# A change to a kernel

A Trainium2 kernel in raw Bass. Each change is traced through the code before it is run; then its result is given, and at the end why.

## The inputs

From the reference program:

~~~python
D_MODEL = 1024
BATCH = 1
SEQ = 256
DEPTH = 2
CHUNK = 64
N_MIXERS = 2
N_SSM_LAYERS = (DEPTH + N_MIXERS - 1) // N_MIXERS
N_ATTN_LAYERS = DEPTH // N_MIXERS
SSM_GROUP = 16
SSM_GROUPS = D_MODEL // SSM_GROUP
SSM_STATE = 64
DT_MIN = 1e-3
DT_MAX = 1e-1
DIFF_HEAD_DIM = 64
DIFF_HEADS = D_MODEL // (2 * DIFF_HEAD_DIM)
V_HEAD_DIM = 2 * DIFF_HEAD_DIM
ROPE_THETA = 10000.0
Q_BLOCK = 128
N_EXPERT_GROUPS = 4
EXPERTS_PER_GROUP = 8
TOP_K = 2
D_EXPERT = D_MODEL // 4
EPS = 1e-6
kernel_name = "hybrid_s5_diffattn_hiermoe_stream"
_drawn_inputs = setup_inputs
def setup_inputs(seed: int = 0) -> dict:
    key = jax.random.key(seed)
    ks = jax.random.split(key, 32)
    f32 = jnp.float32
    def nrm(k, shape, scale):
        return jax.random.normal(k, shape, f32) * scale
    NA, NB, L = N_SSM_LAYERS, N_ATTN_LAYERS, DEPTH
    G, P, HG = SSM_GROUPS, SSM_STATE, SSM_GROUP
    NG, NE, F = N_EXPERT_GROUPS, EXPERTS_PER_GROUP, D_EXPERT
    D = D_MODEL
    n_idx = jnp.arange(P, dtype=f32)
    return {
        'x': nrm(ks[0], (BATCH, SEQ, D), 1.0),
        'norm_mix_g': 1.0 + nrm(ks[1], (L, D), 0.02),
        'norm_ffn_g': 1.0 + nrm(ks[2], (L, D), 0.02),
        'final_norm_g': 1.0 + nrm(ks[3], (D,), 0.02),
        'ssm_w_in': nrm(ks[4], (NA, D, D), D ** -0.5),
        'ssm_lam_re': -0.5 + nrm(ks[5], (NA, G, P), 0.01),
        'ssm_lam_im': math.pi * n_idx + nrm(ks[6], (NA, G, P), 0.01),
        'ssm_log_dt': jax.random.uniform(ks[7], (NA, G), f32, math.log(DT_MIN), math.log(DT_MAX)),
        'ssm_b_re': nrm(ks[8], (NA, G, P, HG), (0.5 / HG) ** 0.5),
        'ssm_b_im': nrm(ks[9], (NA, G, P, HG), (0.5 / HG) ** 0.5),
        'ssm_c_re': nrm(ks[10], (NA, G, HG, P), (0.5 / P) ** 0.5),
        'ssm_c_im': nrm(ks[11], (NA, G, HG, P), (0.5 / P) ** 0.5),
        'ssm_d': nrm(ks[12], (NA, D), 1.0),
        'ssm_w_glu': nrm(ks[13], (NA, D, 2 * D), D ** -0.5),
        'attn_w_qkv': nrm(ks[14], (NB, D, 3 * D), D ** -0.5),
        'attn_lambda_q1': nrm(ks[15], (NB, DIFF_HEAD_DIM), 0.1),
        'attn_lambda_k1': nrm(ks[16], (NB, DIFF_HEAD_DIM), 0.1),
        'attn_lambda_q2': nrm(ks[17], (NB, DIFF_HEAD_DIM), 0.1),
        'attn_lambda_k2': nrm(ks[18], (NB, DIFF_HEAD_DIM), 0.1),
        'attn_subln_g': 1.0 + nrm(ks[19], (NB, V_HEAD_DIM), 0.02),
        'attn_w_o': nrm(ks[20], (NB, D, D), D ** -0.5),
        'moe_w_router_group': nrm(ks[21], (L, D, NG), D ** -0.5),
        'moe_b_router_group': nrm(ks[22], (L, NG), 0.01),
        'moe_w_router_expert': nrm(ks[23], (L, D, NG, NE), D ** -0.5),
        'moe_b_router_expert': nrm(ks[24], (L, NG, NE), 0.01),
        'moe_w_gate': nrm(ks[25], (L, NG, NE, D, F), D ** -0.5),
        'moe_w_up': nrm(ks[26], (L, NG, NE, D, F), D ** -0.5),
        'moe_w_down': nrm(ks[27], (L, NG, NE, F, D), F ** -0.5),
    }
def setup_inputs(seed=0):
    import zlib
    import numpy as np
    out = dict(_drawn_inputs(seed))
    spreads = {}
    factors = {'final_norm_g': 3.013, 'ssm_lam_re': 8.0, 'attn_subln_g': 3.108}
    for name, (base, spread) in spreads.items():
        noise = np.random.default_rng([zlib.crc32(name.encode()), seed]).standard_normal(out[name].shape)
        drawn = base * np.exp(spread * noise) if base else spread * noise
        out[name] = __import__('jax').numpy.asarray(drawn.astype(out[name].dtype))
    for name, factor in factors.items():
        out[name] = (out[name] * factor).astype(out[name].dtype)
    return out
~~~

## The kernel

This version passes the check below. Parts that the changes do not touch are left out, as marked.

~~~python
import math
from contextlib import ExitStack
import numpy as np
import concourse.bass as bass
from concourse import mybir
F32 = mybir.dt.float32
I32 = mybir.dt.int32
BF16 = mybir.dt.bfloat16
ALU = mybir.AluOpType
ACT = mybir.ActivationFunctionType
AX = mybir.AxisListType
P = 128
D = 1024
T = 256
TT = T // P
KD = D // P
EPS = 1e-6
SB = 4
M = T // SB
PAIRS = 32
PC = 32
OCT = 8
# ... lines 23 to 25 left out
NG, NE, FE = 4, 8, 256
E = NG * NE
QE = 4
NQ = E // QE
SLOTS = 32
MAXPASS = T // SLOTS
# ... lines 32 to 39 stand in the diff
C_BEFORE = C_ID + P
C_ONES = C_BEFORE + P
C_SLOT = C_ONES + P
C_SKIP = C_SLOT + T + SLOTS
C_ROPE = C_SKIP + PC
C_STEP = C_ROPE + TT * 4 * 32
C_UPTO = C_STEP + NQ * 7
C_TURN = C_UPTO + 9 * 8
# ... lines 48 to 54 stand in the diff
            at = next(n for n, (s, _) in enumerate(order) if s == LATE)
        slot, last = order.pop(at)
        used[slot] += 1
        plan.append((slot, last, 16 * used[slot]))
        order.append((slot, i))
    return plan
# ... lines 61 to 72 left out
    for tt in range(TT):
# ... lines 74 to 78 left out
def spread(ap, axis, n):
    a = ap.unsqueeze(axis)
    shape = list(a.shape)
    shape[axis] = n
    return a.to_broadcast(shape)
def build(nc, a, out):
    with ExitStack() as ctx:
# ... lines 86 to 88 left out
        def sem(name):
            return ctx.enter_context(nc.semaphore(name))
        ring = sb("ring", [P, UNITS, UNIT])
        x = sb("x", [P, TT, D])
        xr = sb("xr", [P, TT, KD, P])
        hT = sb("hT", [P, KD, T])
        gains = sb("gains", [P, 2, D])
        con = sb("con", [P, C_N])
        wr = sb("wr", [P, 2, KD, NG + E])
# ... lines 98 to 101 left out
        ps = ctx.enter_context(nc.psum_tensor("ps", [P, 8, 512], F32))
        ident = con[:, C_ID:C_ID + P]
        before = con[:, C_BEFORE:C_BEFORE + P]
        ones = con[:, C_ONES:C_ONES + P]
        def part(off, n):
            return work[:, off:off + n]
        Fw = part(0, 4096).rearrange("p (r c) -> p r c", r=PAIRS)
        W2 = part(4096, 8192).rearrange("p (i r c) -> p i r c", i=2, r=PAIRS)
        X = part(12288, 64 * M).rearrange("p (o i r m) -> p o i r m", o=PAIRS // OCT, i=2, r=OCT)
        o = 12288 + 64 * M
        Pw = part(o, 3 * 5 * PAIRS).rearrange("p (i j r) -> p i j r", i=3, j=5)
        o += 480
        sc2 = part(o, 64).rearrange("p (i r) -> p i r", i=2)
        o += 64
        dcol = part(o, 8)
        o += 8
        turns = part(o, 576).rearrange("p (i n r) -> p i n r", i=2, n=9)
        o += 576
        turns8 = part(o, 512).rearrange("p (i n r) -> p i n r", i=2, n=8)
        o += 512
        turns2 = part(o, 128).rearrange("p (i n r) -> p i n r", i=2, n=2)
        o += 128
        skip = part(o, 256).rearrange("p (q c) -> p q c", q=KD)
        o += 256
        drep = part(o, 128)
        o += 128
        assert o <= 18560
        U4 = gains[:].rearrange("p a n -> p (a n)").rearrange("p (r m) -> p r m", r=PAIRS)
        gT = xr[:].rearrange("p a k q -> p (a k q)").rearrange("p (c t) -> p c t", c=KD)
        pre = ring[:, 3:6, :].rearrange("p u n -> p (u n)")
        W1 = pre[:, 0:2048].rearrange("p (i r j c) -> p i r j c", i=2, r=OCT, j=SB)
        W1T = pre[:, 2048:4096].rearrange("p (i r c) -> p i r c", i=2, r=OCT)
        Bn = pre[:, 4096:5120].rearrange("p (i r c) -> p i r c", i=2, r=PAIRS)
        Bb = pre[:, 5120:6144].rearrange("p (i r c) -> p i r c", i=2, r=PAIRS)
        Cn = pre[:, 6144:7168].rearrange("p (i c s) -> p i c s", i=2, c=KD)
        Cc = pre[:, 7168:8192].rearrange("p (i r c) -> p i r c", i=2, r=PAIRS)
        Cb = pre[:, 8192:10240].rearrange("p (i r c) -> p i r c", i=2, r=PAIRS)
        t1 = pre[:, 10240:10752]
        t2 = pre[:, 10752:11264]
        table = ring[:, 2, :].rearrange("p (i r m) -> p i r m", i=2, r=PAIRS)
        lam = pre[0:32, 11264:12288].rearrange("p (n c) -> p n c", c=P)
        lam2 = work[0:32, 12352:13376].rearrange("p (n c) -> p n c", c=P)
        t3 = xr[:, 0, 0:4, :].rearrange("p k q -> p (k q)")
        t4 = xr[:, 0, 4:8, :].rearrange("p k q -> p (k q)")
        decay = ([pre[:, 6144 + 512 * n:6656 + 512 * n] for n in range(2)] +
# ... lines 147 to 152 stand in the diff
        sel = part(o, 128).bitcast(BF16).rearrange("p (a s) -> p a s", a=TT)
        o += 128
        scw = part(o, 256).rearrange("p (a s) -> p a s", a=TT)
        o += 256
        sil = part(o, 256)
        o += 256
        hid = part(o, 256)
        o += 256
        turned_both = part(o, 512)
# ... lines 162 to 164 left out
        lowest = part(o, 1024)
        o += 1024
        parts = [v.bitcast(BF16).rearrange("p (a k q) -> p a k q", a=TT, k=KD)
                 for v in (hT[:, 0:4, :].rearrange("p k t -> p (k t)"), hT[:, 4:8, :].rearrange("p k t -> p (k t)"), lowest)]
        yy = part(o, 1024)
        o += 1024
        lg = part(o, 72).rearrange("p (a n) -> p a n", a=TT)
        o += 72
        slot1 = part(o, 72).rearrange("p (a e) -> p a e", a=TT)
        o += 72
        comb = part(o, 72).rearrange("p (a e) -> p a e", a=TT)
        o += 72
        msk = part(o, 64).rearrange("p (a e) -> p a e", a=TT)
        o += 64
        rt = part(o, 512)
        o += 512
        items = part(o, 2 * ITEMS + NQ).bitcast(I32)
        o += 2 * ITEMS + NQ
        assert o <= 6112
        qk = part(0, 4096).rearrange("p (h t) -> p h t", h=16)
        vv = part(4096, 2048).rearrange("p (a n) -> p a n", a=TT)
        nat = part(6144, 1024).rearrange("p (b n) -> p b n", b=2)
        osb = [part(7168, 1024), part(6144, 1024)]
        oT = part(0, 2048).rearrange("p (k t) -> p k t", k=KD)
        rope1 = part(8192, 512)
        rope2 = part(8704, 512)
        osq2 = part(8192, 1024)
        at = part(9216, 512)
        pv_rest = part(9728, 480)
# ... lines 194 to 202 left out
        s_con, s_x, s_lam, s_bc, s_router, s_gain0, s_gain, s_att = (
            sem(n) for n in ("con_in", "x_in", "lam_in", "bc_in", "router_in", "gain0_in", "gain_in", "att_in"))
        landed = [sem(f"landed{u}") for u in range(SLOTN)]
        out_done = sem("out_done")
        dstep, pstep = sem("dve_steps"), sem("pool_steps")
        squares, var_ready, root_ready, normed = (sem(n) for n in ("squares", "var_ready", "root_ready", "normed"))
        hT_psum, hT_ready = sem("hT_psum"), sem("hT_ready")
        mixed = sem("mixed")
        dt_ready, er_ready, arg_ready, sin_ready = (sem(n) for n in ("dt_ready", "er_ready", "arg_ready", "sin_ready"))
        lam_ready, lam_psum, c_psum, c_ready = (sem(n) for n in ("lam_ready", "lam_psum", "c_psum", "c_ready"))
        cleared = sem("cleared")
        u_done, u4_ready = sem("u_done"), sem("u4_ready")
        w1_ready, w2_ready, w1_turned, w1T_ready = (sem(n) for n in ("w1_ready", "w2_ready", "w1_turned", "w1T_ready"))
        part_ready, rest_ready = sem("part_ready"), sem("rest_ready")
        k_done, k_ready, f_ready, v_done, v_ready = (sem(n) for n in ("k_done", "k_ready", "f_ready", "v_done", "v_ready"))
# ... lines 218 to 224 stand in the diff
            sem(n) for n in ("logits_done", "gate_sub", "gate_exp", "mask_ready", "pos_done", "cum_ready"))
        sel_ready, scw_ready, gathered, xg_ready = (sem(n) for n in ("sel_ready", "scw_ready", "gathered", "xg_ready"))
        gate_done, gu_done, sil_ready, hid_ready, turned = (
            sem(n) for n in ("gate_done", "gu_done", "sil_ready", "hid_ready", "turned"))
        down_done, y0_ready, y1_ready, scat0, scat1 = (
            sem(n) for n in ("down_done", "y0_ready", "y1_ready", "scat0", "scat1"))
        back_ready, x_new = sem("back_ready"), sem("x_new")
        qkv_done, qkv_kept, v_kept, qk_turned, qkT_ready = (
            sem(n) for n in ("qkv_done", "qkv_kept", "v_kept", "qk_turned", "qkT_ready"))
        lam_sum, lam_exp = sem("lam_sum"), sem("lam_exp")
        scores_done, peak_ready, exp_ready, att_ready, att_turned, attT_ready, av_done = (
            sem(n) for n in ("scores_done", "peak_ready", "exp_ready", "att_ready", "att_turned", "attT_ready", "av_done"))
        osq, ovar, oroot, o_ready, o_turned, oT_ready, wo_done = (
            sem(n) for n in ("osq", "ovar", "oroot", "o_ready", "o_turned", "oT_ready", "wo_done"))
        final_ready = sem("final_ready")
        places = [ring[:, u, :] for u in range(UNITS)] + [part(10208, UNIT), part(10208 + UNIT, UNIT), part(6112, UNIT)]
        win = [v.rearrange("p (k n) -> p k n", k=KD) for v in places]
        pairs = [v.rearrange("p (e k f) -> p e k f", e=2, k=KD) for v in places]
        downs = [v.rearrange("p (e k n) -> p e k n", e=2, k=2) for v in places]
        plan = slot_plan()
        def slot_of(i):
            return plan[i][0]
        def landing(i):
            slot, _, count = plan[i]
            return landed[slot], count
# ... lines 250 to 260 left out
        def stack(copy, half, n):
            quad, j = n // 4, n % 4
            ups = ps[:, 2 * half:2 * half + 2, :].rearrange("p b n -> p (b n)").rearrange("p (c m s) -> p c m s", c=KD // 2, s=SB)
            dst = U4[32 * j:32 * j + 32, :, :].rearrange("p (c a) m -> p c a m", a=4)[:, 4 * half:4 * half + 4, quad, :]
            return copy(dst, ups[32 * quad:32 * quad + 32, :, :, SB - 1 - j])
        def table_of(o):
            pr = slice(OCT * o, OCT * o + OCT)
# ... lines 268 to 273 left out
        def _(sp):
            sp.dma_start(x[:], a["x"].rearrange("b (a p) d -> p (b a) d", p=P)).then_inc(s_x, 16)
            sp.dma_start(con[:], a["con"]).then_inc(s_con, 16)
            def columns(i, w, c0, kp):
                u = i if i < UNITS else slot_of(i)
                src = w.rearrange("(p k) n -> p k n" if kp else "(k p) n -> p k n", k=KD)
                sp.dma_start(win[u], src[:, :, c0:c0 + 512]).then_inc(landed[u], 16)
            sp.dma_start(gains[:, 0, :], a["norm_mix_g"][0].partition_broadcast(P)).then_inc(s_gain0, 16)
            columns(0, a["ssm_w_in"][0], 0, True)
            for i, n in enumerate(("re", "im")):
                sp.dma_start(Bn[:, i, :, :], a["ssm_b_" + n][0].rearrange("(r g) p h -> (g p) r h", g=2)).then_inc(s_bc, 16)
                sp.dma_start(Cn[:, i, :, :], a["ssm_c_" + n][0].rearrange("(c g) h p -> (g h) c p", g=8)).then_inc(s_bc, 16)
            columns(1, a["ssm_w_in"][0], 512, True)
            for l in range(2):
                sp.dma_start(wr[:, l, :, 0:NG], a["moe_w_router_group"][l].rearrange("(p k) n -> p k n", k=KD)).then_inc(s_router, 16)
                sp.dma_start(wr[:, l, :, NG:], a["moe_w_router_expert"][l].rearrange("(p k) g e -> p k (g e)", k=KD)).then_inc(s_router, 16)
                sp.dma_start(rb[:, l, 0:NG], a["moe_b_router_group"][l].partition_broadcast(P)).then_inc(s_router, 16)
                sp.dma_start(rb[:, l, NG:], a["moe_b_router_expert"][l].rearrange("g e -> (g e)").partition_broadcast(P)).then_inc(s_router, 16)
            def whole(l, q, j):
                i = unit(l, q, j)
                here, _ = landing(i)
                name = ("moe_w_gate", "moe_w_up", "moe_w_down")[j // 2]
                w = a[name][l].rearrange("g e r c -> (g e) (r c)")
# ... lines 297 to 318 stand in the diff
            whole(0, 1, 0)
            whole(0, 1, 1)
            through = {}
            def freed(i):
                last = plan[i][1]
                if last is None:
                    return
                if 6 * NQ <= last < 6 * NQ + 8:
                    c = last - 6 * NQ
                    if c < 6:
                        sp.wait_ge(qkv_done, 7 + c)
                    else:
                        sp.wait_ge(wo_done, c - 3)
# ... lines 332 to 334 left out
                if (l, q) not in through:
                    sp.wait_ge(cum_ready, l + 1)
                    through[l, q] = passes_through(sp, l, q)
                if j < 2:
                    sp.wait_ge(gate_done, through[l, q])
                elif j < 4:
                    sp.wait_ge(gu_done, through[l, q])
                else:
                    sp.wait_ge(down_done, through[l, q] * 2 + 1)
            for i in range(8, 6 * NQ):
                freed(i)
                whole(0, i // 6, i % 6)
            for c in range(8):
                freed(unit(0, NQ, c))
                if c < 6:
                    columns(unit(0, NQ, c), a["attn_w_qkv"][0], 512 * c, True)
                else:
                    columns(unit(0, NQ, c), a["attn_w_o"][0], 512 * (c - 6), False)
            for i in range(6 * NQ):
                freed(unit(1, 0, i))
                if i == 8:
                    sp.wait_ge(wo_done, 4)
                whole(1, i // 6, i % 6)
            for tt in range(TT):
                sp.wait_ge(final_ready, tt + 1)
                sp.dma_start(out[0, tt * P:(tt + 1) * P, :], xr[:, tt, :, :].rearrange("p k q -> p (k q)")).then_inc(out_done, 16)
            sp.wait_ge(out_done, 32)
        @block.gpsimd
        def _(pool):
            def gain(i, src):
                pool.dma_start(gains[:, i % 2, :], src.partition_broadcast(P)).then_inc(s_gain, 16)
# ... lines 366 to 368 left out
            pool.memset(part(0, 12288), 0.0).then_inc(cleared, 1)
# ... lines 370 to 375 left out
            for v in decay:
                pool.memset(v.rearrange("p (r m) -> p r m", r=OCT)[:, :, 0:1], 0.0).then_inc(cleared, 1)
            v4 = lambda v: v.rearrange("p (r j c) -> p r j c", r=OCT, j=SB)
            v8 = lambda v: v.rearrange("p (r h l) -> p r h l", r=OCT, h=8)
            n = 0
            for o in range(PAIRS // OCT):
                pr = slice(OCT * o, OCT * o + OCT)
                pw = lambda i: spread(Pw[:, i, 1:5, pr].rearrange("p j r -> p r j"), 3, 16)
                cc = lambda i: spread(Cc[:, i, pr, :], 2, SB)
                for i in range(2):
                    pool.tensor_tensor(v4(t3), pw(0 if i == 0 else 2), cc(0), ALU.mult).then_inc(pstep, 1)
                    pool_link(pool.tensor_tensor(v4(t4), pw(1 if i == 0 else 0), cc(1), ALU.mult), n + 2)
                    for g in range(2):
                        h = slice(64 * g, 64 * g + 64)
                        dst = W2[h, i, pr, :].rearrange("p r (s c) -> p r s c", s=SB)[:, :, :, 16 * g:16 * g + 16]
                        ins = pool.tensor_tensor(dst, v4(t3)[h], v4(t4)[h], ALU.subtract)
# ... lines 392 to 405 left out
            full = hT[:].rearrange("p k t -> p (k t)").rearrange("p (n r m) -> p n r m", n=4, r=OCT)[:, :, :, 1:M]
            pool.wait_ge(u_done, 8)
            for o in range(3):
                pr = slice(OCT * o, OCT * o + OCT)
                z = X[:, o, :, :, 1:M]
                sin = table[:, 1, pr, 1:M]
                pool.wait_ge(scanned, o + 1)
                pool.tensor_tensor(full[:, 0:2], z, spread(table[:, 0, pr, 1:M], 1, 2), ALU.mult).then_inc(pstep, 1)
                pool.tensor_tensor(full[:, 2], z[:, 1], sin, ALU.mult).then_inc(pstep, 1)
                pool_link(pool.tensor_tensor(full[:, 3], z[:, 0], sin, ALU.mult), n + 3)
                pool.tensor_tensor(z[:, 0], full[:, 0], full[:, 2], ALU.subtract).then_inc(pstep, 1)
# ... lines 417 to 423 stand in the diff
                    pool.wait_ge(part_ready, 3 * l + i + 1)
                    pool.tensor_tensor(xr[:], xr[:], parts[i], ALU.subtract).then_inc(rest_ready, 1)
            split(0)
            for i, g in ((2, a["norm_mix_g"][1]), (3, a["norm_ffn_g"][1]), (4, a["final_norm_g"])):
                pool.wait_ge(s_gain, 16 * (i - 1))
                pool.wait_ge(normed, 2 * (i - 1))
                if i == 4:
                    pool.wait_ge(mixed, 8)
# ... lines 432 to 435 left out
        def _(act):
            def dma(dst, src, s):
                act.dma_start(dst, src).then_inc(s, 16)
# ... lines 439 to 442 left out
            def square(tt, src):
                act.activation(xr[:, tt, :, :].rearrange("p k q -> p (k q)"), src, ACT.Square,
                               accum_out=small[:, 8 + tt:9 + tt]).then_inc(squares, 1)
            def norm(i, added, first, both):
                if i > 0:
                    act.activation(small[:, 40:41], con[:, C_TURN:C_TURN + 1], ACT.Sqrt)
                for tt in range(TT):
                    if i in (2, 4):
                        if tt == 0:
                            act.wait_ge(scat1, first)
                        elif i == 2:
                            act.wait_ge(x_new, 1)
                        square(tt, total_S[tt])
                    else:
                        act.wait_ge(added, both if tt else first)
                        square(tt, x[:, tt, :])
                act.wait_ge(var_ready, i + 1)
                act.activation(small[:, 12:14], small[:, 10:12], ACT.Sqrt).then_inc(root_ready, 1)
                if i < 4:
                    act.wait_ge(hT_psum, i + 1)
                    for b in range(4):
                        act.copy(hT[:, 2 * b:2 * b + 2, :].rearrange("p k t -> p (k t)"),
                                 ps[:, (4 if i else 0) + b, :]).then_inc(hT_ready, 1)
            norm(0, s_x, 16, 16)
# ... lines 467 to 475 left out
            for i in range(2):
                act.copy(Cc[:, i, :, :].rearrange("p r c -> p (r c)"), ps[:, 4 + i, :]).then_inc(c_ready, 1)
            act.wait_ge(lam_psum, 8)
            for o in range(PAIRS // OCT):
                act.copy(decay[o].rearrange("p (r m) -> p r m", r=OCT)[:, :, 1:M],
                         spread(ps[:, 7, OCT * o:OCT * o + OCT], 2, M - 1)).then_inc(decay_ready, 1)
            def first(o):
                for i in range(2):
                    for g in range(2):
                        h = slice(64 * g, 64 * g + 64)
                        act.copy(W1[h, i, :, 0, 16 * g:16 * g + 16], Bb[h, i, OCT * o:OCT * o + OCT, :]).then_inc(w1_first, 1)
            def own(half):
                act.wait_ge(k_ready, half + 1)
                for j in range(SB):
                    for r in range(4):
                        kps = ps[32 * r:32 * r + 32, 6 + half, :].rearrange("p (q n) -> p q n", q=KD // 2)
                        dst = Fw[32 * j:32 * j + 32, 16 * half:16 * half + 16, :].rearrange("p (q a) n -> p q a n", a=4)
                        act.copy(dst[:, :, r, 32 * (3 - j):P], kps[:, :, 0:32 * (j + 1)]).then_inc(f_ready, 1)
            act.wait_ge(u_done, 4)
            act.wait_ge(normed, 2)
            for n in range(16):
                stack(act.copy, 0, n).then_inc(u4_ready, 1)
# ... lines 498 to 501 left out
            for n in range(16):
                stack(act.copy, 1, n).then_inc(u4_ready, 1)
            for o in range(PAIRS // OCT):
                act.wait_ge(w1_turned, o + 1)
                if o >= 1:
                    act.wait_ge(v_done, 2 * o)
                for b in (0, 2, 1, 3):
                    act.copy(W1T[:, b // 2, 4 * (b % 2):4 * (b % 2) + 4, :].rearrange("p r c -> p (r c)"),
                             ps[:, b, :]).then_inc(w1T_ready, 1)
                if o + 1 < PAIRS // OCT:
                    act.wait_ge(k_done, o + 1)
# ... lines 513 to 526 stand in the diff
                    act.wait_ge(mixed, n)
                act.activation(sig[:, 0, :], ps[:, 5 + 2 * (n % 2), :], ACT.Sigmoid).then_inc(sig_ready, 1)
            def moe(l):
                act.wait_ge(logits_turned, l + 1)
                act.copy(lgT[0:NG + E, :], ps[0:NG + E, 4, 0:T]).then_inc(logits_kept, 1)
                act.copy(parts[0], xr[:]).then_inc(part_ready, 1)
# ... lines 533 to 536 left out
                for i in range(2):
                    act.wait_ge(rest_ready, 2 * l + i + 1)
                    act.copy(parts[i + 1], xr[:]).then_inc(part_ready, 1)
                act.wait_ge(cum_ready, l + 1)
                act.wait_ge(gathered, 2 * first_item(act, l) + 2)
                act.copy(xg[:, 4:8, :].rearrange("p k s -> p (k s)"), ps[:, 5, :]).then_inc(xg_ready, 1)
                for q in range(NQ):
                    n0, passes = passes_of(act, l, q)
                    with act.Fori(0, passes) as p:
# ... lines 546 to 548 left out
                        act.activation(sil, ps[:, 6, 0:256], ACT.Silu).then_inc(sil_ready, 1)
                        act.wait_ge(turned, n + 2)
                        act.wait_ge(scat1, n + 1)
                        act.copy(turned_both, ps[:, 7, :]).then_inc(back_ready, 1)
                        act.wait_ge(gathered, 2 * n + 2 * l + 4)
                        act.copy(xg[:, 4:8, :].rearrange("p k s -> p (k s)"), ps[:, 5, :]).then_inc(xg_ready, 1)
# ... lines 555 to 561 stand in the diff
            dma(subg, a["attn_subln_g"][0].partition_broadcast(P), s_att)
            norm(2, scat1, total + 1, total + 1)
            act.wait_ge(lam_sum, 1)
            act.activation(asm[:, 2:4], asm[:, 0:2], ACT.Exp).then_inc(lam_exp, 1)
            def keep_v(tt):
                for c in range(4, 6):
                    act.wait_ge(qkv_done, 6 * tt + c + 1)
                    act.copy(vv[:, tt, 512 * c - 2048:512 * c - 1536], ps[:, c if tt == 0 else c % 2, :]).then_inc(v_kept, 1)
            def keep_qk(tt, c):
                act.wait_ge(qk_turned, 4 * tt + c + 1)
                act.copy(qk[:, 4 * c:4 * c + 4, tt * P:(tt + 1) * P],
# ... lines 573 to 586 left out
            def keep_att(g):
# ... lines 588 to 590 left out
                act.copy(atT[:, g % 2, :], ps[:, groups[g][4], :]).then_inc(attT_ready, 1)
            def keep_o(n):
                act.wait_ge(av_done, (1, 2, 4, 6)[n])
                act.copy(osb[n // 2][:, 512 * (n % 2):512 * (n % 2) + 512], ps[:, (7, 7, 6, 7)[n], :]).then_inc(osq, 1)
# ... lines 595 to 597 left out
            def keep_oT(b, c, bank):
                act.wait_ge(o_turned, 2 * b + c + 1)
                act.copy(oT[:, 4 * c:4 * c + 4, b * P:(b + 1) * P],
# ... lines 601 to 634 left out
        def _(dve):
# ... lines 636 to 641 left out
            def norm(i):
                dve.wait_ge(squares, 2 * i + 2)
                TS(small[:, 10:12], small[:, 8:10], 1.0 / D, EPS, ALU.mult, ALU.add).then_inc(var_ready, 1)
                dve.wait_ge(root_ready, i + 1)
                link(dve.reciprocal(small[:, 14:16], small[:, 12:14]))
                if i == 0:
                    dve.wait_ge(s_gain0, 16)
                else:
                    dve.wait_ge(s_gain, 16 * i)
                for tt in range(TT):
                    if i < 4:
                        STT(xr[:, tt, :, :], x[:, tt, :].rearrange("p (q k) -> p k q", k=KD), small[:, 14 + tt:15 + tt],
                            gains[:, i % 2, :].rearrange("p (q k) -> p k q", k=KD), ALU.mult, ALU.mult).then_inc(normed, 1)
                    else:
                        STT(xr[:, tt, :, :].rearrange("p k q -> p (k q)"), total_S[tt], small[:, 14 + tt:15 + tt],
                            gains[:, i % 2, :], ALU.mult, ALU.mult).then_inc(final_ready, 1)
# ... lines 658 to 792 left out
            def states(o):
                pr = slice(OCT * o, OCT * o + OCT)
                dve.wait_ge(v_done, 2 * o + 2)
                dve.wait_ge(table_ready, 4 if o >= 2 else 2)
                v = ps[:, 4:6, :].rearrange("p b n -> p (b n)").rearrange("p (r i m) -> p i r m", r=OCT, i=2)[:, :, :, 0:M - 1]
                z = X[:, o, :, :, 1:M]
                cos = spread(table[:, 0, pr, 1:M], 1, 2)
                sin = table[:, 1, pr, 1:M]
                r1, r2 = (b.rearrange("p (i r m) -> p i r m", i=2, r=OCT)[:, :, :, 1:M] for b in (rot1, rot2))
# ... lines 802 to 804 left out
                dve.sem_inc(v_ready, 1)
# ... lines 806 to 810 left out
                for i in range(2):
                    lane = X[:, o, i, :, :].rearrange("p r m -> p (r m)")
# ... lines 813 to 825 left out
                dve.sem_inc(last_state, 1)
            def skips(half):
                dve.wait_ge(k_done, 2 * half + 2)
                taps = ps[:, 6 + half, :].rearrange("p (q n) -> p q n", q=KD // 2)[:, :, 0:PC]
                TTo(taps, taps, skip[:, 4 * half:4 * half + 4, :], ALU.add).then_inc(k_ready, 1)
            tabulate(0)
            for o in range(3):
                weights(o + 1)
                if o == 0:
                    tabulate(1)
                states(o)
                if o >= 1:
# ... lines 838 to 844 stand in the diff
            def first_best(dst, v, n, best, tmp, least):
                link(RED(best, v, AX.X, ALU.max))
                link(TTo(tmp, v, spread(best, 2, n), ALU.is_equal))
                link(STT(tmp, tmp, -16.0, spread(con[:, C_SLOT:C_SLOT + n], 1, TT), ALU.mult, ALU.add))
                link(RED(least, tmp, AX.X, ALU.min))
                link(TTo(dst, tmp, spread(least, 2, n), ALU.is_equal))
            def moe(l):
# ... lines 852 to 858 left out
                link(RED(c2(0), gl, AX.X, ALU.max))
# ... lines 860 to 865 left out
                link(RED(r(64, 8), r48(192).rearrange("p a g e -> p a e g"), AX.X, ALU.add))
                link(RED(c2(0), r(64, 8), AX.X, ALU.max))
# ... lines 868 to 870 left out
                link(RED(r(80, 8), r48(192).rearrange("p a g e -> p a e g"), AX.X, ALU.add))
                dve.wait_ge(gate_exp, 2 * l + 2)
                link(RED(c2(2), r(128, 8), AX.X, ALU.add))
# ... lines 874 to 885 left out
                RED(c2(40), r(8, 4), AX.X, ALU.add)
# ... lines 887 to 889 left out
                RED(c2(2), r(64, 8), AX.X, ALU.add)
                link(RED(c2(44), r(32, 4), AX.X, ALU.add))
# ... lines 892 to 983 left out
            RED(asm[:, 0:2], rope1[:, 0:128].rearrange("p (n c) -> p n c", n=2), AX.X, ALU.add).then_inc(lam_sum, 1)
# ... lines 985 to 988 left out
            def rotate(tt, c):
# ... lines 990 to 997 left out
                src = ps[:, c if tt == 0 else c % 2, :].rearrange("p (h n) -> p h n", h=8)
                ra, rc = (v.rearrange("p (h n) -> p h n", h=8) for v in (rope1, rope2))
                TTo(ra, src, spread(cs, 1, 8), ALU.mult).then_inc(dstep, 1)
                TTo(rc[:, :, 0:32], src[:, :, 32:64], spread(sn[:, 0:32], 1, 8), ALU.mult).then_inc(dstep, 1)
# ... lines 1002 to 1044 left out
            def add_mix(n, bank):
                b, c = n // 2, n % 2
                dve.wait_ge(wo_done, n + 1)
                TTo(x[:, b, 512 * c:512 * c + 512], x[:, b, 512 * c:512 * c + 512], ps[:, bank, :], ALU.add).then_inc(mixed, 1)
# ... lines 1049 to 1076 left out
        def _(pe):
            mm = pe.matmul
# ... lines 1079 to 1089 left out
            for c in range(KD):
                if c % 4 == 0:
                    pe.wait_ge(landed[c // 4], 16)
                if c == 3:
                    pe.wait_ge(lam_ready, 1)
                    for n, row in enumerate([lam2[:, v, :] for v in (1, 2, 3, 4)] + [lam[:, v, :] for v in (5, 6)]):
                        pe.transpose(ps[:, 6, 32 * n:32 * n + 32], row, ident[0:32, 0:32]).then_inc(lam_psum, 1)
                    pe.transpose(ps[:, 7, 0:32], lam2[:, 7, :], ident[0:32, 0:32]).then_inc(lam_psum, 1)
                    pe.transpose(ps[:, 6, 192:200], drep[0:8, :], ident[0:8, 0:8]).then_inc(lam_psum, 1)
                    pe.wait_ge(s_bc, 64)
                    idg = ident.rearrange("p (r g h) -> p r g h", g=2, h=16)
                    for i in range(2):
                        for q in range(KD):
                            for g in range(2):
                                ins = mm(ps[64 * g:64 * g + 64, 4 + i, 64 * q:64 * q + 64], Cn[:, i, q, :], idg[:, :, g, :],
                                         start=True, stop=True)
                    ins.then_inc(c_psum, 1)
                for k in range(KD):
# ... lines 1108 to 1111 left out
                    ins = mm(ps[:, c // 2, 256 * (c % 2):256 * (c % 2) + 256], win[c // 4][:, k, P * (c % 4):P * (c % 4) + P],
                             hT[:, k, :], start=(k == 0), stop=(k == KD - 1))
                ins.then_inc(u_done, 1)
            def taps(o):
                pe.wait_ge(w2_ready, o + 1)
                for r in range(OCT):
                    pair = OCT * o + r
                    q = slice(32 * (pair % 4), 32 * (pair % 4) + 32)
                    at0 = P * (pair // 4 % 4)
                    for lo, hi, tap in ((0, PC, Cb), (PC, P, W2)):
                        for i in range(2):
                            ins = mm(ps[q, 6 + pair // 16, at0 + lo:at0 + hi], W1[:, i, r, 0, :], tap[:, i, pair, 0:hi - lo],
                                     start=(i == 0), stop=(i == 1))
                ins.then_inc(k_done, 1)
            for o in range(PAIRS // OCT):
# ... lines 1127 to 1133 left out
                if o == PAIRS // OCT - 1:
                    for _ in range(2):
                        mm(ps[:, 0, :], ident, con[:, 0:512], start=True, stop=True)
                for i in range(2):
                    for r in range(OCT):
                        ins = pe.transpose(ps[:, 2 * i + r // 4, P * (r % 4):P * (r % 4) + P],
                                           W1[:, i, r, :, :].rearrange("p j c -> p (j c)"), ident)
                ins.then_inc(w1_turned, 1)
                if o >= 1:
                    pe.wait_ge(v_ready, o)
                for r in range(OCT):
                    if r % 4 == 0:
                        pe.wait_ge(w1T_ready, 4 * o + 2 + r // 2)
                    for i in range(2):
                        ins = mm(ps[:, 4 + r // 4, P * (r % 4) + 64 * i:P * (r % 4) + 64 * i + 64], W1T[:, i, r, :],
# ... lines 1149 to 1182 stand in the diff
                    if k % 2 == 0:
                        pe.wait_ge(hT_ready, 8 * l + 5 + k // 2)
                    ins = mm(ps[0:NG + E, 4, 0:T], wr[:, l, k, :], hT[:, k, :], start=(k == 0), stop=(k == KD - 1))
                ins.then_inc(logits_turned, 1)
                pe.wait_ge(logits_kept, l + 1)
                for tt in range(TT):
                    ins = pe.transpose(ps[:, 5, 36 * tt:36 * tt + 36], lgT[0:NG + E, tt * P:(tt + 1) * P], ident[0:NG + E, 0:NG + E])
                ins.then_inc(logits_done, 1)
                pe.wait_ge(mask_ready, l + 1)
                mm(ps[:, 5, 128:160], before, msk[:, 0, :], start=True, stop=True)
                mm(ps[:, 5, 160:192], before, msk[:, 1, :], start=True, stop=False)
                mm(ps[:, 5, 160:192], ones, msk[:, 0, :], start=False, stop=True)
                mm(ps[:, 5, 192:224], ones, msk[:, 0, :], start=True, stop=False)
                mm(ps[:, 5, 192:224], ones, msk[:, 1, :], start=False, stop=True).then_inc(pos_done, 1)
                def gather(ks):
                    for k in ks:
                        for tt in range(TT):
                            for i in range(3):
                                ins = mm(ps[:, 4 + k // 4, P * (k % 4):P * (k % 4) + P], parts[i][:, tt, k, :], sel[:, tt, :],
# ... lines 1202 to 1209 left out
                def project_pair(q, j, done):
                    slots = wait_landed(q, j)
                    for k in range(KD):
                        for e in range(QE):
                            s = slice(32 * e, 32 * e + 32)
                            ins = mm(ps[s, 6 + j // 2, 0:256], xg[:, k, s], pairs[slots[e // 2]][:, e % 2, k, :],
                                     start=(k == 0), stop=(k == KD - 1))
                    ins.then_inc(done, 1)
                def turn_hid(n):
                    pe.wait_ge(scw_ready, 2 * n + 2 * l + 2)
                    pe.wait_ge(hid_ready, n + 2)
                    for tt in range(TT):
                        pe.transpose(ps[:, 7, 256 + P * tt:256 + P * tt + P], scw[:, tt, :], ident)
                    for k in range(2):
                        ins = pe.transpose(ps[:, 7, P * k:P * k + P], hid[:, P * k:P * k + P], ident)
# ... lines 1225 to 1228 left out
                gather(range(KD))
                for q in range(NQ):
                    n0, passes = passes_of(pe, l, q)
                    with pe.Fori(0, passes) as p:
# ... lines 1233 to 1239 left out
                        gather(range(4, KD))
                        slots = wait_landed(q, 4)
                        pe.wait_ge(back_ready, n + 1)
                        for half in range(2):
                            for k in range(2):
                                for e in range(QE):
                                    s = slice(32 * e, 32 * e + 32)
                                    ins = mm(ps[s, 6 + half, :], hidT[:, P * k + 32 * e:P * k + 32 * e + 32],
                                             downs[slots[e // 2]][:, e % 2, k, 512 * half:512 * half + 512],
                                             start=(k == 0), stop=(k == 1))
                            ins.then_inc(down_done, 1)
                        for half, (y_here, scat) in enumerate(((y0_ready, scat0), (y1_ready, scat1))):
                            pe.wait_ge(y_here, n + 1)
                            for tt in range(TT):
                                ins = mm(ps[:, 2 * tt + half, :], swT[:, P * tt:P * tt + P],
                                         yy[:, 512 * half:512 * half + 512], start=False, stop=True, skip_group_check=True)
# ... lines 1256 to 1264 stand in the diff
            turn(1)
            moe(0)
            turn(2)
            def project(tt, c):
                slot = slot_of(unit(0, NQ, c))
                pe.wait_ge(*landing(unit(0, NQ, c)))
# ... lines 1271 to 1277 left out
                for k in range(KD):
                    ins = mm(ps[:, c if tt == 0 else c % 2, :], hT[:, k, tt * P:(tt + 1) * P], win[slot][:, k, :],
                             start=(k == 0), stop=(k == KD - 1))
                ins.then_inc(qkv_done, 1)
            def turn_qk(tt, c):
# ... lines 1283 to 1286 left out
                for h in range(4):
                    ins = pe.transpose(ps[:, (6 if tt == 0 else 2) + c % 2, P * h:P * h + P], nat[:, c % 2, P * h:P * h + P], ident)
                ins.then_inc(qk_turned, 1)
            def scores(g):
# ... lines 1291 to 1295 left out
                for h in range(heads):
                    for j in range(2):
                        s = slice(64 * j, 64 * j + 64)
                        ins = mm(ps[:, sbank + j, keys * h:keys * h + keys], qk[s, h0 + h, b * P:(b + 1) * P],
                                 qk[s, 8 + h0 + h, 0:keys], start=True, stop=True)
                ins.then_inc(scores_done, 1)
            def turn_att(g):
# ... lines 1303 to 1305 left out
                for n in range(4):
                    ins = pe.transpose(ps[:, groups[g][4], P * n:P * n + P], at[:, P * n:P * n + P], ident)
# ... lines 1308 to 1329 left out
            def out_proj(n, bank):
# ... lines 1331 to 1334 left out
                if n:
                    pe.wait_ge(mixed, 4 + min(n, 2))
# ... lines 1337 to 1407 left out
~~~

## The check

Each version is built for the chip and then run in the instruction-level simulator with its race detector on. The run must end, and the outputs must be finite and agree with the reference within bounds. A version can fail by a data race, a semaphore race, a deadlock, NaN or inf, wrong values, a read of memory that it has not written, or a refusal by the build. The simulator fills memory that was never written with NaN and refuses most reads of bytes that still belong to an earlier tile.

## Change 1, to the kernel above

~~~diff
--- before.py
+++ after.py
@@ -32,8 +32,9 @@
 UNIT = 4096
 UNITS = 6
 SLOTN = 9
-TURNS = (0, 1, 6, 7, 2, 4, 3, 5)
+TURNS = (4, 5, 6, 7, 0, 1, 3, 2)
 LATE = 8
+DENSE = (2, 2, 1, 1, 0, 0, 0, 0, 0)
 ITEMS = 32
 NO = -1.0e30
 C_ID = 0
@@ -48,7 +49,7 @@
 C_N = C_TURN + 1
 def slot_plan():
     dense = range(6 * NQ, 6 * NQ + 16)
-    order, used, plan = [(s, None) for s in TURNS] + [(LATE, None)], [1] * UNITS + [0] * (SLOTN - UNITS), []
+    order, used, plan = [(s, None) for s in TURNS] + [(LATE, None)], list(DENSE), []
     for i in range(2 * 6 * NQ + 8):
         at = next(n for n, (s, _) in enumerate(order) if not (s == LATE and i in dense))
         if i == 6 * NQ + 16:
@@ -147,6 +148,8 @@
                  [xr[:, 1, 4 * n:4 * n + 4, :].rearrange("p k q -> p (k q)") for n in range(2)])
         rot1, rot2 = pre[:, 4096:5120], pre[:, 11264:12288]
         sig = part(0, 1024).rearrange("p (n c) -> p n c", n=2)
+        act_y = part(16936, 1024).rearrange("p (b s n) -> p b s n", b=2, s=SB)
+        GLU_AT = ((0, 3), (1, 2))
         o = 0
         xg = part(o, 1024).rearrange("p (k s) -> p k s", k=KD)
         o += 1024
@@ -218,7 +221,7 @@
         bbar_ready, pow_ready, w1_first = sem("bbar_ready"), sem("pow_ready"), sem("w1_first")
         turns_ready, table_ready, decay_ready = (sem(n) for n in ("turns_ready", "table_ready", "decay_ready"))
         scanned, state, last_state = (sem(n) for n in ("scanned", "state", "last_state"))
-        y_done, g_ready = sem("y_done"), sem("g_ready")
+        y_done, gelu_ready, g_turned, g_ready = (sem(n) for n in ("y_done", "gelu_ready", "g_turned", "g_ready"))
         glu_done, sig_ready, glu_prod = sem("glu_done"), sem("sig_ready"), sem("glu_prod")
         logits_turned, logits_kept = sem("logits_turned"), sem("logits_kept")
         logits_done, gate_sub, gate_exp, mask_ready, pos_done, cum_ready = (
@@ -297,22 +300,28 @@
                 e0 = QE * q + 2 * (j % 2)
                 src = w[e0:e0 + 2, :].rearrange("e (p n) -> p e n", p=P)
                 sp.dma_start(places[slot_of(i)].rearrange("p (e n) -> p e n", e=2), src).then_inc(here, 16)
+            def glu(half, c):
+                u = GLU_AT[half][c]
+                src = a["ssm_w_glu"][0].rearrange("(k p) n -> p k n", k=KD)
+                c0 = 1024 * half + 512 * c
+                sp.dma_start(win[u], src[:, :, c0:c0 + 512]).then_inc(landed[u], 16)
             sp.wait_ge(u_done, 4)
-            whole(0, 0, 0)
+            glu(0, 0)
             sp.wait_ge(u_done, 8)
-            whole(0, 0, 1)
+            glu(1, 0)
             sp.wait_ge(v_done, 8)
             sp.wait_ge(w1T_ready, 16)
             sp.wait_ge(k_done, 4)
-            columns(3, a["ssm_w_glu"][0], 512, False)
+            glu(0, 1)
             sp.wait_ge(state, 3)
             sp.wait_ge(last_state, 1)
-            for u in (2, 4, 5):
-                columns(u, a["ssm_w_glu"][0], 512 * (u - 2), False)
-            sp.wait_ge(y_done, PAIRS)
+            glu(1, 1)
+            whole(0, 0, 0)
+            whole(0, 0, 1)
+            sp.wait_ge(g_turned, 4)
             whole(0, 0, 2)
             whole(0, 0, 3)
-            sp.wait_ge(glu_done, 3)
+            sp.wait_ge(glu_done, 2)
             whole(0, 0, 4)
             whole(0, 0, 5)
             sp.wait_ge(glu_done, 4)
@@ -417,7 +426,7 @@
                 pool_link(pool.tensor_tensor(z[:, 1], full[:, 1], full[:, 3], ALU.add), n + 5)
                 n += 5
                 pool.sem_inc(state, 1)
-            pool.wait_ge(y_done, PAIRS)
+            pool.wait_ge(y_done, 4)
             gain(1, a["norm_ffn_g"][0])
             def split(l):
                 for i in range(2):
@@ -513,14 +522,26 @@
                     first(o + 1)
                 if o >= 2:
                     own(o - 2)
+            def gelu(o):
+                act.wait_ge(y_done, o + 1)
+                if o >= 2:
+                    act.wait_ge(g_turned, o - 1)
+                act.activation(act_y[:, o % 2, :, :].rearrange("p s (r c) -> p r s c", r=4),
+                               ps[:, o, :].rearrange("p (r s c) -> p r s c", r=4, s=SB), ACT.Gelu_apprx_tanh).then_inc(gelu_ready, 1)
+            def keep_g(o):
+                act.wait_ge(g_turned, o + 1)
+                act.copy(gT[:, 2 * o:2 * o + 2, :].rearrange("p c (m s) -> p c s m", s=SB),
+                         ps[:, o, :].rearrange("p (c s m) -> p c s m", c=2, s=SB)).then_inc(g_ready, 1)
             act.wait_ge(table_ready, 4)
-            for b in range(4):
-                act.wait_ge(y_done, 8 * b + 8)
-                for n in range(16):
-                    quad, s = n // 4, n % 4
-                    src = ps[32 * s:32 * s + 32, b, :].rearrange("p (c a m) -> p c a m", c=2, a=4)[:, :, quad, :]
-                    dst = gT[32 * quad:32 * quad + 32, 2 * b:2 * b + 2, :].rearrange("p c (m s) -> p c m s", s=SB)[:, :, :, s]
-                    act.activation(dst, src, ACT.Gelu_apprx_tanh).then_inc(g_ready, 1)
+            gelu(0)
+            gelu(1)
+            keep_g(0)
+            keep_g(1)
+            act.wait_ge(last_state, 1)
+            gelu(2)
+            keep_g(2)
+            gelu(3)
+            keep_g(3)
             for n in range(4):
                 act.wait_ge(glu_done, n + 1)
                 if n >= 1:
@@ -555,7 +576,7 @@
                         act.wait_ge(down_done, 2 * n + 3)
                         act.copy(yy[:, 512:1024], ps[:, 7, :]).then_inc(y1_ready, 1)
                 return passes_through(act, l)
-            norm(1, mixed, 2, 4)
+            norm(1, mixed, 3, 4)
             total = moe(0)
             for n, name in enumerate(("q1", "k1", "q2", "k2")):
                 dma(lam4[:, n, :], a["attn_lambda_" + name][0].partition_broadcast(P), s_att)
@@ -838,7 +859,7 @@
                     skips(o - 1)
             states(3)
             for n in range(4):
-                tt, c = n // 2, n % 2
+                tt, c = n % 2, n // 2
                 dve.wait_ge(sig_ready, n + 1)
                 link(TTo(sig[:, 1, :], ps[:, 4 + 2 * (n % 2), :], sig[:, 0, :], ALU.mult))
                 TTo(x[:, tt, 512 * c:512 * c + 512], x[:, tt, 512 * c:512 * c + 512], sig[:, 1, :], ALU.add).then_inc(mixed, 1)
@@ -1149,34 +1170,60 @@
                                  U4[:, OCT * o + r, :], start=True, stop=True)
                     if r % 4 == 3:
                         ins.then_inc(v_done, 1)
-            def y(pair):
-                return ps[:, pair // 8, 64 * (pair % 8):64 * (pair % 8) + 64]
-            for o in range(4):
+            def y(o):
+                def rows(r):
+                    h = r // 4
+                    return ps[64 * h:64 * h + 64, o, P * (r % 4):P * (r % 4) + P]
                 pe.wait_ge(f_ready, 16 if o < 2 else 32)
-                for r in range(OCT * o, OCT * o + OCT):
-                    mm(y(r), Fw[:, r, :], U4[:, r, :], start=(r % 8 == 0), stop=False, skip_group_check=True)
+                for r in range(OCT):
+                    mm(rows(r), U4[:, OCT * o + r, :], Fw[:, OCT * o + r, :], start=(r % 4 == 0), stop=False, skip_group_check=True)
                 if o < 3:
                     pe.wait_ge(state, o + 1)
                 else:
                     pe.wait_ge(last_state, 1)
                 for r in range(OCT):
                     for i in range(2):
-                        ins = mm(y(OCT * o + r), W2[:, i, OCT * o + r, :], X[:, o, i, r, :], start=False, stop=(i == 1),
+                        ins = mm(rows(r), X[:, o, i, r, :], W2[:, i, OCT * o + r, :], start=False, stop=(i == 1),
                                  skip_group_check=True)
-                    ins.then_inc(y_done, 1)
-            for n in range(4):
-                tt, c = n // 2, n % 2
-                if n >= 2:
-                    pe.wait_ge(mixed, n - 1)
-                for half in range(2):
-                    u = 2 + 2 * half + c
-                    pe.wait_ge(landed[u], 16)
-                    for k in range(KD):
-                        if n == 0 and half == 0 and k % 2 == 0:
-                            pe.wait_ge(g_ready, 8 * k + 16)
+                ins.then_inc(y_done, 1)
+            def turn_g(o):
+                pe.wait_ge(gelu_ready, o + 1)
+                for c in range(2):
+                    h = slice(64 * c, 64 * c + 64)
+                    for i in range(SB):
+                        ins = pe.transpose(ps[:, o, 256 * c + 64 * i:256 * c + 64 * i + 64], act_y[h, o % 2, i, :], ident[h, h])
+                ins.then_inc(g_turned, 1)
+            def glu(n, ks):
+                tt, c = n % 2, n // 2
+                for k in ks:
+                    if n < 2 and k % 2 == 0:
+                        pe.wait_ge(g_ready, k // 2 + 1)
+                    for half in range(2):
+                        u = GLU_AT[half][c]
+                        if k == 0:
+                            pe.wait_ge(landed[u], 16 * DENSE[u])
                         ins = mm(ps[:, 4 + 2 * (n % 2) + half, :], gT[:, k, tt * P:(tt + 1) * P], win[u][:, k, :],
                                  start=(k == 0), stop=(k == KD - 1))
-                ins.then_inc(glu_done, 1)
+                if k == KD - 1:
+                    ins.then_inc(glu_done, 1)
+            y(0)
+            y(1)
+            turn_g(0)
+            turn_g(1)
+            y(2)
+            pe.wait_ge(v_ready, 4)
+            glu(0, range(4))
+            turn_g(2)
+            y(3)
+            pe.wait_ge(f_ready, 32)
+            glu(1, range(4))
+            turn_g(3)
+            glu(0, range(4, KD))
+            glu(1, range(4, KD))
+            pe.wait_ge(mixed, 1)
+            glu(2, range(KD))
+            pe.wait_ge(mixed, 2)
+            glu(3, range(KD))
             def moe(l):
                 pe.wait_ge(s_router, 128)
                 for k in range(KD):
@@ -1256,9 +1303,7 @@
                             ins.then_inc(scat, 1)
             def residual(l):
                 for tt in range(TT):
-                    pe.wait_ge(mixed, 4 * l + 2 * tt + 2)
-                    if l == 1:
-                        pe.wait_ge(mixed, 8)
+                    pe.wait_ge(mixed, 3 + tt if l == 0 else 8)
                     for half in range(2):
                         mm(ps[:, 2 * tt + half, :], ident, x[:, tt, 512 * half:512 * half + 512], start=True, stop=True)
             residual(0)
~~~

### Trace

1. Hunks in order.
- Constants: `TURNS` reordered, `DENSE` added; `slot_plan` starts its counts from `DENSE`.
- `act_y` at work columns 16936 to 17960, and `GLU_AT`.
- Semaphores `gelu_ready`, `g_turned` added.
- SP: the GLU weights go to ring 0, 1, 3, 2; expert units 0 and 1 move later; the waits become `g_turned` 4 and `glu_done` 2.
- Pool: `y_done` 4 replaces `PAIRS`.
- ACT: `gelu` and `keep_g` replace 64 small Gelu writes; `norm(1, mixed, 3, 4)`.
- DVE: `tt, c = n % 2, n // 2`.
- PE: `y` swaps its operands; `turn_g` and a split `glu` are new; `residual` waits change.

2. Slots. The queue is 4, 5, 6, 7, 0, 1, 3, 2, 8, so units 0 to 8 take these in turn. `DENSE` is two for rings 0 and 1 (input projection, then GLU), one for 2 and 3, none elsewhere. Unit 0 on slot 4 gets count 16, unit 4 on slot 0 gets 48, unit 6 on slot 3 gets 32. The issued DMAs match: ring 0 gets `columns(0)`, `glu(0, 0)`, then unit 4. The counts agree.

3. Are ring bytes free at each DMA? Ring 0 after `u_done` 4 (c = 0..3 read `win[0]`), ring 1 after `u_done` 8. Ring 3 holds W1 and W1T and keeps the waits `v_done` 8, `w1T_ready` 16, `k_done` 4. Ring 2 (`table`) and rings 4 and 5 (B, C, decay, rot) follow `state` 3 and `last_state` 1, exactly where the removed loop loaded 2, 4, 5. Units 4 and 5 to rings 0 and 1 follow `glu_done` 2, when both c = 0 products have read them. Units 6 and 7 to rings 3 and 2 follow `glu_done` 4.

4. Slots 6 and 7 are work columns 10208 to 14304 and 14304 to 18400, covering part of W2, X, `act_y` and most of `skip`. They load after `g_turned` 4. That is incremented after `turn_g(3)`, which follows `y(3)` through `gelu(3)` and its `y_done` 4. PE reads of W2, X and `act_y` are finished then; `skip` was read before `k_ready`, on which `f_ready` and y depend.

5. Does `act_y` overwrite something live? X ends at 16384, Pw at 16864, sc2 at 16928, dcol at 16936; then `turns` to 17512 and `turns8` to 18024. So it covers `turns` and part of `turns8`. `act.wait_ge(table_ready, 4)` stands before `gelu(0)`. The tabulating code is left out; that wait is for the complete table, the printed purpose of the turns, and no printed line reads them afterwards.

6. Shapes in `y(o)`. `U4[:, pair, :]` is [128, 64], `Fw[:, pair, :]` [128, 128], so the output is 64 partitions by 128 columns, at partitions 64h, columns 128*(r%4) of bank o. r = 0 starts on quadrants 0 and 1, r = 4 on 2 and 3. The Trainium skill's PSUM page says a start clears the bits of the bank only in the quadrants written; r = 1..3 then overwrite clear columns, and the W2 products accumulate. The second start does not harm the first half. Moving width is 128, legal.

7. Layout. The row is 64h+m, the column 128*(r%4)+32s+c. `gelu` reorders to act_y[., s, 32*(r%4)+c]. `turn_g` takes [64, 128] at partitions 64c and gives [128, 64] at column 256c+64s. `keep_g` maps (c s m) to chunk 2o+c, time 4m+s. The removed code put pair 8b+4c+quad at gT[32*quad, 2b+c, 4m+s]: the same place. `ident[h, h]` is an identity block on the same start partition as its operand.

8. `turn_g` has K = 64 at row 0 for c = 0 and at row 64 for c = 1, both writing all partitions of bank o with no wait between. Is that a PSUM conflict? The skill says two TensorE writes from different row tiles into one bank × quadrant can collide on the chip, although matmuls issue and complete in order. The columns are disjoint (0 to 255, 256 to 511), so values cannot differ by order. The printed lines do not show whether the race detector models row tiles within one engine queue; this remains an open risk.

9. PSUM ownership. `gelu(0)` reads bank 0 after `y_done` 1 while PE writes bank 1; `turn_g(0)` rewrites bank 0 after `gelu_ready` 1; `keep_g(0)` follows `g_turned` 1. `glu(0)` starts in banks 4 and 5 after `v_ready` 4, the last DVE read of v. `glu(1)` starts in 6 and 7 after `f_ready` 32, ACT's last read of the taps. `residual(0)` reuses banks 0 to 3 after PE has passed `g_ready` 4.

10. Buffer reuse: `gelu(2)` waits `g_turned` 1 and `gelu(3)` waits 2, the readers of the same half. For `gT` = xr, chunks 0..3 overlap t3 and t4, whose Pool use precedes `table_ready` 4, for which ACT waits before `gelu(0)`; chunks 4..7 overlap decay[2] and [3], and ACT waits `last_state` 1 before `keep_g(2)`.

11. Deadlock walk. PE: y(0), y(1) need `state` 1, 2; turn_g(0), (1) need the first two gelus, which need y and `table_ready` 4. y(2) needs `state` 3. glu(0, 0..3) needs `g_ready` 2 and landed[0], landed[1] at 32, issued early by SP. turn_g(2) needs gelu(2): `last_state` from DVE, y_done 3, g_turned 1. y(3), turn_g(3), then k = 4 and 6 wait `g_ready` 3 and 4. SP waits `g_turned` 4 only after all four GLU loads are issued. No cycle appears.

12. `glu` increments only when its last k is 7, so the halves with range(4) add nothing; order is n = 0, 1, 2, 3. glu(2) waits `mixed` 1 before rewriting banks 4 and 5, glu(3) `mixed` 2. DVE handles (tt, c) = (0,0), (1,0), (0,1), (1,1), so tt 0 is complete at 3 and tt 1 at 4, as `norm` and `residual` ask.

13. `square(0)` at `mixed` 3 writes xr[:, 0], gT chunks 0..3, which glu(3) also reads. Could it still be running? ACT has already waited `glu_done` 4 for its fourth sigmoid, so no. The sigmoid buffer at columns 0 to 1024 overlaps Fw; `glu_done` 1 follows y(3).

14. Pool's `gain(1)` overwrites half of U4; `y_done` 4 is the last U4 read.

15. Forecast: no certain fault is found. The riskiest new accesses are `act_y` over the turns, closed by `table_ready` 4, and the row-tiled transposes of `turn_g`, where only a detector of row-tile bank conflicts would object. A pass is expected, with a race as the likeliest alternative.

Verdict before the run: it passes the check (chance of passing: 73 in 100).

### Result

The version failed with a data race.

~~~text
PsumBankConflict: PSUM bank conflict (core 0): PE WRITE(ps) and the earlier PE WRITE(ps) both use PSUM bank 0, partitions 0-31, and nothing orders them: the earlier instruction is PE instruction #430 and engine PE is only synchronized with PE instructions through #402. PSUM collision: two Tensor Engine matmuls from different row tiles (stationary operands at SBUF partitions 0 and 64, tiling mode 64x128) write the same PSUM bank quadrant (partitions 0-127 and 0-127) without ordering. The PE array runs different row tiles of one tiling mode concurrently; on trn2 this is NRT error 1004 (PSUM_COLLISION) at 4 or more fp32 columns per matmul and silently wrong sums at 1-2 columns.
Prior Instruction I-5566 :  PE Matmult out=[dt.float32@ps_set+192:[[4096, 128], [1, 64]]] in=[dt.float32@con_set:[[1089, 64], [1, 64]], dt.float32@work_set+17320:[[18560, 64], [1, 128]]] start_tensor_calc=True stop_tensor_calc=True is_transpose=True tile_size=(64, 128) tile_position=(0, 0) 
Current Instruction I-5567 :  PE Matmult out=[dt.float32@ps_set+256:[[4096, 128], [1, 64]]] in=[dt.float32@con_set+69760:[[1089, 64], [1, 64]], dt.float32@work_set+1204776:[[18560, 64], [1, 128]]] start_tensor_calc=True stop_tensor_calc=True is_transpose=True tile_size=(64, 128) tile_position=(64, 0) 
~~~

## Trying a fix

Step 8 named it: in `turn_g(0)`, I-5566 (`c` = 0, `i` = 3, column 192, row tile 0) and I-5567 (`c` = 1, `i` = 0, column 256, row tile 64) share bank 0. One 128-row transpose per `i` removes row tiles; `keep_g` must follow its column order.

~~~diff
--- before.py
+++ after.py
@@ -532,5 +532,5 @@
                 act.wait_ge(g_turned, o + 1)
                 act.copy(gT[:, 2 * o:2 * o + 2, :].rearrange("p c (m s) -> p c s m", s=SB),
-                         ps[:, o, :].rearrange("p (c s m) -> p c s m", c=2, s=SB)).then_inc(g_ready, 1)
+                         ps[:, o, :].rearrange("p (s c m) -> p c s m", c=2, s=SB)).then_inc(g_ready, 1)
             act.wait_ge(table_ready, 4)
             gelu(0)
@@ -1189,8 +1189,6 @@
             def turn_g(o):
                 pe.wait_ge(gelu_ready, o + 1)
-                for c in range(2):
-                    h = slice(64 * c, 64 * c + 64)
-                    for i in range(SB):
-                        ins = pe.transpose(ps[:, o, 256 * c + 64 * i:256 * c + 64 * i + 64], act_y[h, o % 2, i, :], ident[h, h])
+                for i in range(SB):
+                    ins = pe.transpose(ps[:, o, P * i:P * i + P], act_y[:, o % 2, i, :], ident)
                 ins.then_inc(g_turned, 1)
             def glu(n, ks):
~~~

Each transpose now spans all 128 rows, so no two row tiles meet in a bank. Row 64c+m of `act_y` becomes column 128i+64c+m, which the new `(s c m)` view sends to the same place in `gT`. Four outputs of 128 columns fill the bank exactly, and counts stay the same. `y` splits columns over different quadrants, not rows. The remaining risk is a later fault that this early stop hid, in the split `glu` or the reordered slots. Chance of passing: 83 in 100.

The patched version passed the check.

The run confirms the patch: the build, the race detector and the values all pass, so the hunks in `turn_g` and `keep_g` agree on the layout; neither was tested alone, and the patched version was not run on a chip. The patch cures the fault with no added wait. It gives up only the split into two 64-row halves, eight transposes per `o` becoming four. The swapped `y`, the split `glu` and the new slots stay.

## Why change 1 failed

The deciding rule stands in the Trainium skill's PSUM page: two TensorE writes from different row tiles of one tiling mode must not meet unordered in one bank × quadrant, and software has to keep them apart. Disjoint columns do not help.

A chip would likely be harmed too: that page measured error 1004 at 4 or more fp32 columns, and these transposes write 64.

Before the change there was no `turn_g`: the Gelu writes went straight into `gT`, and the products of `y` contracted over all 128 partitions.

The trace in hindsight. Step 8 reached the very pair, with "no wait between". It then argued that the columns are disjoint, "so values cannot differ by order", and left the detector's view as "an open risk". That treats issue order and separate columns as softening the conflict. The page it cited gives the unit as bank × quadrant and leaves it to software to synchronize different row tiles, so the fault lay in the code itself, not in one unlucky schedule.

The printed code also shows the safe form: `scores` uses row tiles `64 * j` but sends them to separate banks, `ps[:, sbank + j, ...]`.

Step 15 then ranked this beside `act_y` over the turns and forecast a pass. Its clause that "only a detector of row-tile bank conflicts would object" is false: the page reports the error from the chip itself. Of the deciding steps, 6, 7 and 11 hold.

To carry over. When a change adds matmuls or transposes over fewer than 128 contraction partitions, list each one's start partition and output bank. Two row tiles of one tiling mode writing one bank × quadrant unordered can collide, whatever their columns and although one queue issues both.
